# A change to a kernel

A Trainium2 kernel in raw Bass. Each change is traced through the code before it is run; then its result is given, and at the end why.

## The inputs

From the reference program:

~~~python
D_MODEL = 1024
BATCH = 1
SEQ = 512
DEPTH = 2
CHUNK = 64
EPS = 1e-6
D_RNN = 1536
RNN_BLOCKS = 16
BLOCK_W = D_RNN // RNN_BLOCKS
CONV_WIDTH = 4
LRU_C = 8.0
HEAD_DIM = 64
N_Q_HEADS = D_MODEL // HEAD_DIM
N_KV_HEADS = 2
GROUP = N_Q_HEADS // N_KV_HEADS
WINDOW = 128
WINDOW_CHUNKS = WINDOW // CHUNK
KEYS_PER_BLOCK = WINDOW_CHUNKS * CHUNK
NEG_INF = -1e30
D_FF = ((8 * D_MODEL // 3 + 255) // 256) * 256
kernel_name = "yoco_rglru_swa_sink_alibi_sandwich"
_drawn_inputs = setup_inputs
def setup_inputs(seed: int = 0) -> dict:
    key = jax.random.key(seed)
    ks = jax.random.split(key, 24)
    n_a = DEPTH // 2
    n_b = DEPTH - n_a
    f32 = jnp.float32
    nrm = lambda k, shape, fan: jax.random.normal(k, shape, f32) * fan ** -0.5
    gain = lambda k, shape: 1.0 + 0.05 * jax.random.normal(k, shape, f32)
    a0 = jax.random.uniform(ks[9], (n_a, D_RNN), f32, 0.9, 0.999)
    sig = a0 ** (1.0 / LRU_C)
    return {
        "x": jax.random.normal(ks[0], (BATCH, SEQ, D_MODEL), f32),
        "a_w_in": nrm(ks[1], (n_a, D_MODEL, 2 * D_RNN), D_MODEL),
        "a_conv_w": nrm(ks[2], (n_a, CONV_WIDTH, D_RNN), CONV_WIDTH),
        "a_conv_b": 0.01 * jax.random.normal(ks[3], (n_a, D_RNN), f32),
        "a_w_rg": nrm(ks[4], (n_a, RNN_BLOCKS, BLOCK_W, BLOCK_W), BLOCK_W),
        "a_b_rg": 0.01 * jax.random.normal(ks[5], (n_a, RNN_BLOCKS, BLOCK_W), f32),
        "a_w_ig": nrm(ks[6], (n_a, RNN_BLOCKS, BLOCK_W, BLOCK_W), BLOCK_W),
        "a_b_ig": 0.01 * jax.random.normal(ks[7], (n_a, RNN_BLOCKS, BLOCK_W), f32),
        "a_lam": jnp.log(sig / (1.0 - sig)),
        "a_w_out": nrm(ks[8], (n_a, D_RNN, D_MODEL), D_RNN),
        "kv_norm": gain(ks[10], (D_MODEL,)),
        "w_kv": nrm(ks[11], (D_MODEL, 2 * N_KV_HEADS * HEAD_DIM), D_MODEL),
        "b_w_q": nrm(ks[12], (n_b, D_MODEL, N_Q_HEADS * HEAD_DIM), D_MODEL),
        "b_sinks": jax.random.normal(ks[13], (n_b, N_Q_HEADS), f32),
        "b_w_o": nrm(ks[14], (n_b, N_Q_HEADS * HEAD_DIM, D_MODEL), N_Q_HEADS * HEAD_DIM),
        "ffn_w_gu": nrm(ks[15], (DEPTH, D_MODEL, 2 * D_FF), D_MODEL),
        "ffn_w_down": nrm(ks[16], (DEPTH, D_FF, D_MODEL), D_FF),
        "mix_pre": gain(ks[17], (DEPTH, D_MODEL)),
        "mix_post": gain(ks[18], (DEPTH, D_MODEL)),
        "ffn_pre": gain(ks[19], (DEPTH, D_MODEL)),
        "ffn_post": gain(ks[20], (DEPTH, D_MODEL)),
    }
def setup_inputs(seed=0):
    import zlib
    import numpy as np
    out = dict(_drawn_inputs(seed))
    spreads = {}
    factors = {'a_b_rg': 23.658, 'a_b_ig': 8.0}
    for name, (base, spread) in spreads.items():
        noise = np.random.default_rng([zlib.crc32(name.encode()), seed]).standard_normal(out[name].shape)
        drawn = base * np.exp(spread * noise) if base else spread * noise
        out[name] = __import__('jax').numpy.asarray(drawn.astype(out[name].dtype))
    for name, factor in factors.items():
        out[name] = (out[name] * factor).astype(out[name].dtype)
    return out
~~~

## The kernel

This version passes the check below. Parts that the changes do not touch are left out, as marked.

~~~python
import concourse.bass as bass
from concourse import mybir
from contextlib import ExitStack
F32 = mybir.dt.float32
F32R = mybir.dt.float32r
BF16 = mybir.dt.bfloat16
I32 = mybir.dt.int32
ALU = mybir.AluOpType
ACT = mybir.ActivationFunctionType
AX = mybir.AxisListType
P = 128
D, S, R, FF = 1024, 512, 1536, 2816
DC, RC, FC = D // P, R // P, FF // P
TC = S // P
BW = 96
HD, HEADS, CHUNK = 64, 16, 64
EPS = 1e-6
MASKED = 1e33
W_COLS = 1024
T_IN = 0
T_OUT = T_IN + 32
T_GU = [T_OUT + RC, 0]
T_DN = [T_GU[0] + 2 * FC, 0]
T_KV = T_DN[0] + FC
T_K, T_V = T_KV, T_KV + 2
T_Q = T_KV + 2
Q_TILE = [T_KV + 1, T_KV + 3] + [T_Q + m for m in range(2, DC)]
T_O = T_Q + DC
T_GU[1] = T_O + DC
T_DN[1] = T_GU[1] + 2 * FC
T_END = T_DN[1] + FC
LAST_K = 4
RI_AT = [0, 256, 640 - 128]
RI_COLS = 896
R_TILE, I_TILE = 6, 7
R_CONV_W, R_CONV_B, R_BRG, R_BIG, R_LAM, R_KV, R_Q, R_ROWS = 0, 48, 60, 72, 84, 96, 104, 112
START_PARTS = [(0, 0, 4), (0, 4, 8), (1, 0, 4), (1, 4, 8), (2, 0, 8), (3, 0, 8)]
PLAIN = 3
# ... lines 39 to 45 stand in the diff
C0, CP = 4, 6
CK = 2 * CP
PHASES = [1, 2, 6, 3, 7, 5, 4]
UNITS = [(q, u) for q in PHASES for u in ((2, 0, 1) if q == 4 else (0, 1, 2))]
SUMS = [("S1", 0), ("S3", 0), ("S2", 0), ("T3", 0), ("T2", 0), ("T3", 1), ("T2", 1), ("T3", 2), ("T2", 2),
        ("T4", 0), ("T4", 1), ("S4", 0), ("T4", 2), ("T1", 0), ("T1", 1), ("T1", 2)]
FIXES = ["C11", "D", "C12", "C12X", "X", "C21"]
# ... lines 53 to 57 left out
def early_place(t):
    for first in (T_GU[0], T_KV, T_GU[1]):
# ... lines 60 to 62 left out
def own_raw(t):
    return t - T_Q - 2 if T_Q + 2 <= t < T_O else None
def raw_before(t):
    t -= 4
    while t >= 0 and (is_gate_tile(t) or own_raw(t) is not None or chunk_place(t) in range(4, CK)):
# ... lines 68 to 74 stand in the diff
        n += 16 * dmas_of(t)
        t = raw_before(t)
    return n
def pair_of_seven(t):
    for f in range(2):
        p = t - T_GU[f]
# ... lines 81 to 88 left out
def chunk_of(t):
    return 0 if t < T_GU[1] else 1
def upto(t):
    return sum(pair_of_seven(i) is None and chunk_place(i) is None for i in range(t + 1))
def unit(f, q, u=None):
    return len(UNITS) * f + max(i for i, at in enumerate(UNITS) if at[0] == q and u in (None, at[1])) + 1
def summed(f, name, u=0):
    return len(SUMS) * f + SUMS.index((name, u)) + 1
def fixed(f, name):
    return len(FIXES) * f + FIXES.index(name) + 1
def plain_row(f, k):
# ... lines 100 to 108 stand in the diff
    def inc(self, ins):
        ins.then_inc(self.sem, 1)
        self.n += 1
        return self.n
def trunk(nc, x, a_w_in, a_conv_w, a_conv_b, a_w_rg, a_b_rg, a_w_ig, a_b_ig, a_lam, a_w_out,
          kv_norm, w_kv, b_w_q, b_sinks, b_w_o, ffn_w_gu, ffn_w_down,
          mix_pre, mix_post, ffn_pre, ffn_post, out):
    at = {"top": (nc.sbuf_base + 511) // 512 * 512}
    def sb(name, shape, dt=F32, offset=None):
        n = 2 if dt == BF16 else 4
        for d in shape[1:]:
            n *= d
        if offset is None:
            offset = at["top"]
            at["top"] += (n + 31) // 32 * 32
        at[name] = offset
        return nc.alloc_sbuf_tensor_at(name, shape, dt, offset=offset)
    h = sb("h", [P, TC, D])
    x_hi = sb("x_hi", [P, DC, S], F32R)
    x_lo = sb("x_lo", [P, DC, S], F32R)
    raw = sb("raw", [P, 4, W_COLS])
    w_hi = sb("w_hi", [P, 4, W_COLS], F32R)
    w_lo = sb("w_lo", [P, 4, W_COLS], F32R)
# ... lines 132 to 135 left out
    junk = sb("junk", [P, D], BF16)
# ... lines 137 to 143 left out
    rnn = sb("rnn", [P, R_ROWS])
# ... lines 145 to 151 left out
    sinks = sb("sinks", [P, DC, TC, 2])
# ... lines 153 to 163 left out
    root2 = sb("root2", [P, S], F32, at["junk"])
# ... lines 165 to 176 left out
    m1 = sb("m1", [P, HS])
    m7 = sb("m7", [P, HS])
    u2 = sb("u2", [P, HS])
    at["top"] = at["up"]
    s1_f = sb("s1_f", [P, CP, HS])
# ... lines 182 to 187 stand in the diff
    hr = sb("hr", [P, 2, W_COLS], F32, at["hid"])
    s1_r = sb("s1_r", [P, CP, HS], F32R, at["up"])
    hid_r = sb("hid_r", [P, FC, S], F32R, at["hid"])
    early_hi = sb("early_hi", [P, 2, W_COLS], F32R, at["t_lo"])
    early_lo = sb("early_lo", [P, 2, W_COLS], F32R, at["t_lo"] + 8 * W_COLS)
    early_kv_hi = sb("early_kv_hi", [P, 2, W_COLS], F32R, at["hid"])
    early_kv_lo = sb("early_kv_lo", [P, 2, W_COLS], F32R, at["hid"] + 8 * W_COLS)
    x_f = sb("x_f", [P, DC, S], F32, at["hid"] + 4 * S * (FC - 2 * DC))
    t_f = sb("t_f", [P, 4, DC // 2, HS], F32, at["hid"] + 4 * S * (FC - DC))
    at["top"] = U
    o_hi = sb("o_hi", [P, DC, S], F32R)
    o_lo = sb("o_lo", [P, DC, S], F32R)
# ... lines 200 to 212 left out
    raw_q67 = sb("raw_q67", [P, 2, W_COLS])
    end_b = at["top"]
    raw_q25 = sb("raw_q25", [P, 4, W_COLS], F32, at["o_lo"])
    assert max(end_a, end_f, end_b) <= nc.sbuf_usable_end, (end_a, end_f, end_b, nc.sbuf_usable_end)
    win_v = a_w_in[0].rearrange("(k p) (g m c) -> p k g m c", p=P, g=2, c=P)
    wout_v = a_w_out[0].rearrange("(k p) n -> k p n", p=P)
    gu_v = [ffn_w_gu[f].rearrange("(k p) (u m c) -> p k u m c", p=P, u=2, c=P) for f in range(2)]
    dn_v = [ffn_w_down[f].rearrange("(k p) n -> k p n", p=P) for f in range(2)]
    kv_v = w_kv.rearrange("(k p) (u n) -> p k u n", p=P, u=2)
# ... lines 222 to 227 stand in the diff
    gain_pre = [ffn_pre[0:1, :], None, ffn_pre[1:2, :]]
    last_tile = [T_OUT + RC - 1, T_DN[0] + FC - 1, T_O + DC - 1, T_DN[1] + FC - 1]
    with ExitStack() as ctx:
        ps = ctx.enter_context(nc.psum_tensor("ps", [P, 8, S], F32))
# ... lines 232 to 235 left out
        def halves(t):
            i = early_place(t)
            if i is None:
                return w_hi[:, t % 4, :], w_lo[:, t % 4, :]
            if t >= T_KV and t < T_GU[1]:
                return early_kv_hi[:, i, :], early_kv_lo[:, i, :]
            return early_hi[:, i, :], early_lo[:, i, :]
        def raw_of(t):
            i = own_raw(t)
            if i is None:
                return raw[:, t % 4, :]
            return raw_q25[:, i, :] if i < 4 else raw_q67[:, i - 4, :]
        def turned_in(t):
            return ps[:, 2 * t:2 * t + 2, :].rearrange("p b (k n) -> p (b k) n", n=P)
        early_tok, late_tok = slice(0, HS), slice(HS, S)
# ... lines 251 to 264 left out
        def chunk_b(q, u):
            tile, cols = {1: (upper, left), 2: (lower, left), 6: (upper, left), 3: (lower, right), 7: (upper, right),
                          5: (lower, right), 4: (lower, left)}[q]
            return tile[u][:, :, cols]
        def chunk_a(q, u):
            if q == 5:
                return s1_f[:, 2 * u:2 * u + 2, :]
            rows, tok = {1: (first_rows, early_tok), 2: (second_rows, early_tok), 6: (first_rows, early_tok),
                         3: (second_rows, early_tok), 7: (first_rows, late_tok), 4: (second_rows, late_tok)}[q]
            return rows(u, tok)
        def pair_of_tokens(ring, place):
            return ring[:, place, :].rearrange("p (a n) -> p a n", n=HS)
# ... lines 277 to 282 left out
        def chunk_a_lo(q, u):
# ... lines 284 to 289 left out
            rows, tok = {6: (first_rows, early_tok), 3: (second_rows, early_tok), 7: (first_rows, late_tok),
                         4: (second_rows, late_tok)}[q]
            return rows(u, tok, hid_r)
        def pair_of_weights(ring, place):
            return ring[:, place, :].rearrange("p (a n) -> p a n", n=S)
        def chunk_b_hi(q, u):
            if PHASES.index(q) % 2 == 0 and u < 2:
                return x_hi[:, 4 * u:4 * u + 2, :]
            return pair_of_weights(w_hi, 1 + u if PHASES.index(q) % 2 else 0)
        def chunk_b_lo(q, u):
            if PHASES.index(q) % 2 == 0 and u < 2:
                return x_hi[:, 4 * u + 2:4 * u + 4, :]
            return pair_of_weights(w_lo, 1 + u if PHASES.index(q) % 2 else 0)
# ... lines 303 to 306 left out
        def sem(name):
            return ctx.enter_context(nc.semaphore(name))
# ... lines 309 to 313 left out
        raw_landed = [sem(f"raw_landed{s}") for s in range(4)]
        own_landed = [sem(f"own_landed{i}") for i in range(DC - 2)]
# ... lines 316 to 321 left out
        unit_done = sem("unit_done")
# ... lines 323 to 329 left out
        fixes_done = sem("fixes_done")
# ... lines 331 to 335 left out
        pool_steps = sem("pool_steps")
        params_ready = sem("params_ready")
        rows_ready = sem("rows_ready")
        rnn_ready = sem("rnn_ready")
# ... lines 340 to 346 stand in the diff
        acc_ready = sem("acc_ready")
        sq_ready = sem("sq_ready")
        std_ready = sem("std_ready")
        h_ready = sem("h_ready")
# ... lines 351 to 410 left out
        hid_ready = sem("hid_ready")
# ... lines 412 to 444 left out
        def _(sp):
            def raw_free(t):
                last = raw_before(t)
                if last < 0:
                    return
                if pair_of_seven(last) is not None:
                    f, c = pair_of_seven(last)
                    sp.wait_ge(s4_ready, SEVEN * f + c + 1)
                elif chunk_place(last) is not None:
                    sp.wait_ge(b_low_ready, unit(chunk_of(last), 7, chunk_place(last) // 2))
                else:
                    sp.wait_ge(w_lo_ready, upto(last))
            def chunks(t, src):
                raw_free(t)
                dst = raw[:, t % 4, :].rearrange("p (k n) -> p k n", n=P)
                sp.dma_start(dst, src).then_inc(raw_landed[t % 4], 16)
            def rows(t, src):
                raw_free(t)
                sp.dma_start(raw[:, t % 4, :], src).then_inc(raw_landed[t % 4], 16)
# ... lines 464 to 467 left out
            def load_gates(t):
                g, which = t // 8, t % 8 - R_TILE
                if g == 0:
                    sp.wait_ge(zero_ready, 1)
                else:
                    sp.wait_ge(w_lo_ready, t - 8 + 1)
# ... lines 474 to 477 left out
            def load_gains(b):
                if b == 0:
                    sp.wait_ge(w_lo_ready, T_OUT)
                else:
                    sp.wait_ge(h_ready, TC * b)
                sp.dma_start(gpost[:, :], gain_post[b].broadcast_to([P, D])).then_inc(post_landed, 16)
                if b == 0 or b == 2:
                    if b == 2:
                        sp.wait_ge(hn_ready, TC)
                    sp.dma_start(gpre[:, :], gain_pre[b].broadcast_to([P, D])).then_inc(pre_landed, 16)
            def load_x(c):
                sp.dma_start(h[:, c, :], x[0, c * P:(c + 1) * P, :]).then_inc(x_landed[c], 16)
# ... lines 490 to 496 left out
            sp.dma_start(r_rows[0:48, :], a_conv_w[0].rearrange("w (c p) -> (w c) p", p=P)).then_inc(params_landed, 16)
            for row, v in ((R_CONV_B, a_conv_b[0]), (R_BRG, a_b_rg[0].rearrange("n c -> (n c)")),
                           (R_BIG, a_b_ig[0].rearrange("n c -> (n c)")), (R_LAM, a_lam[0])):
                sp.dma_start(r_rows[row:row + 12, :], v.rearrange("(c p) -> c p", p=P)).then_inc(params_landed, 16)
            for row, v in ((R_KV, kv_norm), (R_Q, mix_pre[1])):
                sp.dma_start(r_rows[row:row + 8, :], v.rearrange("(c p) -> c p", p=P)).then_inc(params_landed, 16)
            sp.dma_start(sinks_in[:, :], b_sinks[0:1, :].broadcast_to([P, HEADS])).then_inc(params_landed, 16)
# ... lines 504 to 508 left out
            for k in range(RC):
                rows(T_OUT + k, wout_v[k])
                if k == 4:
                    load_gains(0)
            def load_ffn(f):
                for p in range(2 * FC):
                    chunks(T_GU[f] + p, gu_v[f][:, :, p % 2, p // 2, :])
                    if p == 10:
                        load_gains(2 * f + 1)
                def chunk_row(k):
                    p = k - C0 - 4
                    if p == 0:
                        sp.wait_ge(lo_4, SEVEN * (f + 1))
                    elif p == 2:
                        sp.wait_ge(p3_done, SEVEN * (f + 1))
                    elif p == 6:
                        sp.wait_ge(hidlo_ready, plain_row(f, C0 - 1) + 1)
                    sp.dma_start(chunk_raw(k), dn_v[f][k]).then_inc(chunk_landed[p], 16)
                for k in range(C0 + 2):
                    rows(T_DN[f] + k, dn_v[f][k])
                chunk_row(C0 + 4)
                chunk_row(C0 + 5)
                for k in range(C0 + 2, C0 + 4):
                    rows(T_DN[f] + k, dn_v[f][k])
                for k in range(C0 + 6, C0 + CK):
# ... lines 534 to 563 stand in the diff
                for g in range(2):
                    sp.dma_start(raw[HD * g:HD * g + HD, t % 4, :], o_v[g, m, :, :]).then_inc(raw_landed[t % 4], 16)
                if m == 0:
                    load_gains(2)
            load_ffn(1)
            for t in range(TC - 1):
                sp.wait_ge(h_ready, 3 * TC + t + 1)
                sp.dma_start(out[0, t * P:(t + 1) * P, :], h[:, t, :]).then_inc(out_stored, 16)
            for half in range(2):
                sp.wait_ge(h_ready, 4 * TC + half)
                cols = slice(half * S, half * S + S)
                sp.dma_start(out[0, S - P:S, cols], h[:, TC - 1, cols]).then_inc(out_stored, 16)
            sp.wait_ge(out_stored, 16 * (TC + 1))
        @block.gpsimd
        def _(pool):
# ... lines 579 to 587 left out
            for n in range(HEADS):
                nc.gpsimd.memset(slopes[:, n:n + 1], -(2.0 ** (-8.0 * (n + 1) / HEADS)))
            nc.gpsimd.iota(dist_i[:, :], pattern=[[-1, WIN]], base=CHUNK, channel_multiplier=1)\
                .then_inc(consts_ready, 1)
# ... lines 592 to 615 stand in the diff
            nc.gpsimd.memset(k_lo[:, 0:CHUNK].bitcast(F32), 0.0).then_inc(kpad_ready, 1)
        @block.scalar
        def _(act):
            def split_hi(t):
                if t >= T_END:
                    return
# ... lines 622 to 629 stand in the diff
                    if t < T_KV:
                        act.wait_ge(ylo_ready, RC)
                    elif t < T_GU[1]:
                        act.wait_ge(hidlo_ready, plain_row(0, C0 - 1) + 1)
                        act.wait_ge(unit_done, unit(0, 4))
                    else:
                        act.wait_ge(o_ready, PAIRS_H)
                elif t >= 4 and pair_of_seven(t - 4) is not None:
                    f = pair_of_seven(t - 4)[0]
                    act.wait_ge([p2_done, p6_done, p3_done, p5_done][t % 4], SEVEN * (f + 1))
                elif t >= 4 and chunk_place(t - 4) is not None:
                    f, i = chunk_of(t), t % 4
                    act.wait_ge(unit_done, unit(f, 4, 2) if i == 0 else unit(f, 5, i - 1))
                elif t >= 4:
# ... lines 644 to 646 left out
                else:
                    nc.scalar.copy(halves(t)[0], raw_of(t)).then_inc(w_hi_ready, 1)
            def root_mean_square(n, src):
                nc.scalar.activation(junk[:, :], src, ACT.Square, scale=D ** -0.5, accum_out=ss[:, n:n + 1])\
# ... lines 651 to 785 left out
                x_high(b, 2)
                pre(b, 3)
                split_hi(n + 4)
                x_high(b, 3)
# ... lines 790 to 795 stand in the diff
                def token_sum_high(i):
                    act.wait_ge(t_ready, 4 * f + T_ORDER.index(i) + 1)
                    dst = t_hi[:, 2 * i:2 * i + 2, :].rearrange("p a (b n) -> p (a b) n", n=HS)
                    nc.scalar.copy(dst, t_f[:, i, :, :]).then_inc(thi_ready, 1)
                def landed(c):
                    for t in (T + 2 * (PLAIN + c), T + 2 * (PLAIN + c) + 1):
                        act.wait_ge(raw_landed[t % 4], raw_count(t))
                def a_high(c):
                    t = T + 2 * (PLAIN + c)
                    act.wait_ge(raw_landed[t % 4], raw_count(t))
# ... lines 806 to 822 left out
                def a22_high(c):
                    t = T + 2 * (PLAIN + c) + 1
                    act.wait_ge(raw_landed[t % 4], raw_count(t))
# ... lines 826 to 837 left out
                def keep_p1(c):
# ... lines 839 to 841 left out
                    nc.scalar.copy(m1[:, :], ps[:, 3 * (c % 2), 0:HS]).then_inc(m1_ready, 1)
                def keep_p7(c):
# ... lines 844 to 846 left out
                    nc.scalar.copy(m7[:, :], ps[:, 3 * (c % 2) + 1, 0:HS]).then_inc(m7_ready, 1)
                def keep_p1_p6(c):
# ... lines 849 to 851 left out
                    nc.scalar.copy(u2[:, :], ps[:, 3 * (c % 2), 0:HS]).then_inc(u2_ready, 1)
                def silu_11(c):
                    act.wait_ge(c11_ready, n0 + c + 1)
                    first = hid[:, PLAIN + c, 0:HS]
                    nc.scalar.activation(first, first, ACT.Silu).then_inc(silu11, 1)
                def silu_12(c):
                    act.wait_ge(p3_done, n0 + c + 1)
                    nc.scalar.activation(hid[:, PLAIN + c, HS:], ps[:, 3 * (c % 2), 0:HS], ACT.Silu).then_inc(silu_ready, 1)
                def hid_high(k):
                    act.wait_ge(hid_ready, FC * f + k + 1)
# ... lines 862 to 864 left out
                    elif k < C0 + CK + 2:
                        act.wait_ge(tiles_done, upto(T_DN[f] + i))
                    else:
                        act.wait_ge(unit_done, unit(f, 5 if i != 4 else 4))
                    nc.scalar.copy(t_hi[:, i, :], hid[:, k, :]).then_inc(hidhi_ready, 1)
                def chunk_a_high(q, u):
                    if q == 1:
                        act.wait_ge(hid_ready, FC * (f + 1))
                        act.wait_ge(p3_done, n0 + SEVEN)
                    elif q == 2:
                        if u > 0:
                            act.wait_ge(tiles_done, upto(T_DN[f] + u - 1))
                    else:
                        act.wait_ge(unit_done, unit(f, {6: 1, 3: 1, 7: 2, 5: 2, 4: 6}[q], u))
                        act.wait_ge(sums_ready, summed(f, {6: "S2", 3: "S4", 7: "S3", 5: "S1", 4: "S1"}[q]))
                    nc.scalar.copy(chunk_a_hi(q, u), chunk_a(q, u)).then_inc(a_high_ready, 1)
                def chunk_b_high(q, u):
                    if q == 1:
# ... lines 883 to 886 left out
                        for t in (T_DN[f] + C0 + 2 * u, T_DN[f] + C0 + 2 * u + 1):
                            if u < 2:
                                act.wait_ge(raw_landed[t % 4], raw_count(t))
                            else:
                                act.wait_ge(chunk_landed[t - T_DN[f] - C0 - 4], 16 * (f + 1))
                    elif q == 2:
# ... lines 893 to 895 left out
                    else:
                        act.wait_ge(unit_done, unit(f, {6: 1, 3: 2, 7: 6, 5: 3, 4: 7}[q], u))
# ... lines 898 to 902 left out
                        if at[0] == q:
                            chunk_b_high(*at)
                            chunk_a_high(*at)
                def keep_base():
                    act.wait_ge(base_done, f + 1)
                    act.wait_ge(hid_ready, FC * (f + 1))
                    for t in range(2):
                        ins = nc.scalar.copy([keep_b0, keep_b1][t][:, :], c22[t])
                    ins.then_inc(base_kept, 1)
                def keep_1():
                    act.wait_ge(unit_done, unit(f, 1))
                    for t in range(2):
                        ins = nc.scalar.copy(keep_m[:, t, :], c22[t])
                    ins.then_inc(p1_kept, 1)
                def keep_6():
                    act.wait_ge(unit_done, unit(f, 6))
# ... lines 919 to 921 left out
                def keep_7(t):
                    act.wait_ge(fixes_done, fixed(f, "C11"))
                    if t == 0:
                        act.wait_ge(p7_half, f + 1)
                    else:
                        act.wait_ge(unit_done, unit(f, 7))
                    nc.scalar.copy(keep_m[:, t, :], c22[t]).then_inc(p7_kept, 1)
                def keep_5():
                    act.wait_ge(fixes_done, fixed(f, "C12"))
                    act.wait_ge(unit_done, unit(f, 5))
                    for t in range(2):
                        ins = nc.scalar.copy(keep_u[:, t, :], c22[t])
                    ins.then_inc(p5_kept, 1)
# ... lines 935 to 947 left out
                for c in range(SEVEN - 1):
# ... lines 949 to 957 left out
                    silu_11(c)
                    if c > 0:
                        silu_12(c - 1)
# ... lines 961 to 966 stand in the diff
                keep_p7(c)
                hid_high(0)
                keep_p1_p6(c)
# ... lines 970 to 991 left out
                chunk_high(7)
                keep_6()
                chunk_high(5)
# ... lines 995 to 1005 stand in the diff
                hid_high(k + 3)
                for k in range(C0 + CK, FC - LAST_K):
                    split_hi(T_DN[f] + k + 3)
# ... lines 1009 to 1011 left out
            act.wait_ge(tiles_done, upto(T_KV))
            act.wait_ge(kpad_ready, 1)
            nc.scalar.mul(k_hi[:, CHUNK:], bank(0), HD ** -0.5).then_inc(khi_ready, 1)
            split_hi(T_Q + 2)
            def q_high(m):
                act.wait_ge(tiles_done, upto(Q_TILE[m]))
# ... lines 1018 to 1021 left out
            split_hi(T_Q + 3)
            nc.scalar.activation(std[:, 35:36], eps[:, 0:1], ACT.Exp)
            act.wait_ge(tiles_done, upto(T_V))
            for g in range(2):
                head = slice(HD * g, HD * g + HD)
                ins = nc.scalar.copy(v_diag[head, :, g, :], ps[head, 2, :].rearrange("p (c n) -> p c n", n=CHUNK))
            ins.then_inc(vdiag_ready, 1)
            split_hi(T_Q + 4)
# ... lines 1030 to 1040 left out
            def divided(m):
                act.wait_ge(den_ready, m + 1)
                for j in range(TC):
                    n = 2 * j + 1
                    ins = nc.scalar.mul(s_sb[:, m % 2, j, :, 1, :], s_sb[:, m % 2, j, :, 1, :], sm[:, m % 2, 5, n:n + 1])
# ... lines 1046 to 1092 left out
        def _(dve):
# ... lines 1094 to 1097 left out
            def split_lo(t):
# ... lines 1099 to 1106 left out
                else:
                    hi, lo = halves(t)
                    v.tensor_tensor(lo, raw_of(t), hi.bitcast(F32), ALU.subtract).then_inc(w_lo_ready, 1)
# ... lines 1110 to 1113 left out
            def x_low(b, t):
                dve.wait_ge(xhi_ready, TC * b + t + 1)
                cols = slice(t * P, (t + 1) * P)
                v.tensor_tensor(x_lo[:, :, cols], turned_in(t), x_hi[:, :, cols].bitcast(F32), ALU.subtract)\
                    .then_inc(xlo_ready, 1)
            def normalise_x(i):
# ... lines 1120 to 1126 left out
                cols = slice(k0 * P, k1 * P)
                v.scalar_tensor_tensor(out=work[:, t % 2, cols], in0=h[:, t, cols], scalar=r, in1=acc(3)[:, cols],
                                       op0=ALU.mult, op1=ALU.mult).then_inc(first_hn, 1)
# ... lines 1130 to 1146 left out
            v.tensor_copy(rnn[:, :], ps[:, 3, 0:R_ROWS]).then_inc(rnn_ready, 1)
# ... lines 1148 to 1181 left out
            def with_gate(g):
                for j in range(3):
                    dve.wait_ge(ti_ready, 3 * g + j + 1)
                    v.scalar_tensor_tensor(out=t_i[:, j, :], in0=t_i[:, j, :], scalar=1.0, in1=xc[:, j, :],
                                           op0=ALU.add, op1=ALU.mult).then_inc(gated_xc, 1)
# ... lines 1187 to 1197 left out
            def gated_state(g, j):
# ... lines 1199 to 1201 left out
                v.tensor_tensor(t_i[:, j, :], t_i[:, j, :], gate[:, c % 4, :], ALU.mult).then_inc(y_ready, 1)
# ... lines 1203 to 1273 left out
            def after_pre(b, t):
# ... lines 1275 to 1277 left out
                if b == 1:
                    v.tensor_scalar(work[:, 1, :], h[:, t, :], r, None, ALU.mult).then_inc(hn_ready, 1)
# ... lines 1280 to 1282 left out
                v.scalar_tensor_tensor(out=work[:, 1, :], in0=h[:, t, :], scalar=r, in1=gpre[:, :], op0=ALU.mult,
                                       op1=ALU.mult).then_inc(hn_ready, 1)
# ... lines 1285 to 1304 left out
            def ffn(f):
                T, n0 = T_GU[f], SEVEN * f
                def gated(n):
                    dve.wait_ge(tiles_done, upto(T + 2 * n + 1))
                    dve.wait_ge(silu_ready, FC * f + n + 1)
                    v.tensor_tensor(hid[:, n, :], hid[:, n, :], bank(2 * n % 8 + 1), ALU.mult).then_inc(hid_ready, 1)
# ... lines 1311 to 1324 left out
                def token_sum_low(i):
                    dve.wait_ge(thi_ready, 4 * f + T_ORDER.index(i) + 1)
# ... lines 1327 to 1336 left out
                def weight_sums(c):
                    for u in range(2):
                        dve.wait_ge(raw_landed[tile_of(c, u) % 4], raw_count(tile_of(c, u)))
# ... lines 1340 to 1374 left out
                def up_1(c):
                    dve.wait_ge(p4_done, n0 + c + 1)
                    dve.wait_ge(u2_ready, n0 + c + 1)
                    if c >= 2:
                        dve.wait_ge(hid_ready, FC * f + PLAIN + c - 1)
                    v.tensor_tensor(up[:, c % 2, 0:HS], ps[:, 3 * (c % 2) + 1, 0:HS], u2[:, :], ALU.add)\
                        .then_inc(c21_ready, 1)
                def up_2(c):
                    dve.wait_ge(p5_done, n0 + c + 1)
                    dve.wait_ge(m7_ready, n0 + c + 1)
                    v.tensor_tensor(up[:, c % 2, HS:], ps[:, 3 * (c % 2), 0:HS], m7[:, :], ALU.add).then_inc(c22_ready, 1)
                def gated_seven(c):
# ... lines 1387 to 1390 left out
                    v.tensor_tensor(hid[:, n, :], hid[:, n, :], up[:, c % 2, :], ALU.mult).then_inc(hid_ready, 1)
# ... lines 1392 to 1398 left out
                def chunk_a_low(q, u):
                    dve.wait_ge(a_high_ready, unit(f, q, u))
                    v.tensor_tensor(chunk_a_lo(q, u), chunk_a(q, u), chunk_a_hi(q, u).bitcast(F32), ALU.subtract)                        .then_inc(a_low_ready, 1)
                def chunk_b_low(q, u):
                    dve.wait_ge(b_high_ready, unit(f, q, u))
# ... lines 1404 to 1409 left out
                def chunk_t3_t2(u):
                    for p in (2 * u, 2 * u + 1):
                        if u == 2:
                            dve.wait_ge(chunk_landed[p - 4], 16 * (f + 1))
                        else:
                            dve.wait_ge(raw_landed[p], raw_count(T_DN[f] + C0 + p))
                        dve.wait_ge(chunk_landed[p + 2], 16 * (f + 1))
                    chunk_sum(upper[u][:, :, right], lower[u][:, :, right], upper[u][:, :, right], ALU.subtract)
                    dve.wait_ge(b_low_ready, unit(f, 1, u))
                    dve.wait_ge(sums_ready, summed(f, "T3", u))
                    chunk_sum(upper[u][:, :, left], upper[u][:, :, right], upper[u][:, :, left], ALU.add)
                def chunk_t4(u):
                    dve.wait_ge(sums_ready, summed(f, "T2", u))
                    dve.wait_ge(b_low_ready, unit(f, 2, u))
                    chunk_sum(lower[u][:, :, left], lower[u][:, :, left], upper[u][:, :, left], ALU.subtract)
                def chunk_t1(u):
                    dve.wait_ge(sums_ready, summed(f, "T2", u))
                    dve.wait_ge(b_low_ready, unit(f, 3, u))
                    chunk_sum(lower[u][:, :, right], lower[u][:, :, right], upper[u][:, :, left], ALU.subtract)
                def chunk_ahead():
                    a11, a12 = all_rows(C0, early_tok), all_rows(C0 + CP, early_tok)
                    a21, a22 = all_rows(C0, late_tok), all_rows(C0 + CP, late_tok)
                    dve.wait_ge(hid_ready, FC * (f + 1))
# ... lines 1433 to 1439 left out
                    dve.wait_ge(a_low_ready, unit(f, 1))
# ... lines 1441 to 1449 left out
                    dve.wait_ge(a_low_ready, unit(f, 2))
# ... lines 1451 to 1454 left out
                def fix_c11():
                    dve.wait_ge(p1_kept, f + 1)
                    dve.wait_ge(unit_done, unit(f, 2))
                    for t in range(2):
                        ins = v.tensor_tensor(c11[t], c11[t], keep_m[:, t, :], ALU.add)
                    ins.then_inc(fixes_done, 1)
                def fix_c12():
                    dve.wait_ge(p6_kept, f + 1)
                    dve.wait_ge(p7_kept, 2 * f + 2)
                    v.tensor_tensor(keep_u[:, :, :], keep_u[:, :, :], keep_m[:, :, :], ALU.subtract).then_inc(fixes_done, 1)
                    dve.wait_ge(fixes_done, fixed(f, "D"))
                    dve.wait_ge(unit_done, unit(f, 3))
                    for t in range(2):
                        ins = v.tensor_tensor(c12[t], c12[t], keep_u[:, t, :], ALU.add)
                    ins.then_inc(fixes_done, 1)
                def fix_c21():
                    dve.wait_ge(unit_done, unit(f, 4))
                    for t in range(2):
                        ins = v.tensor_tensor(c21[t], c21[t], keep_m[:, t, :], ALU.add)
                    ins.then_inc(fixes_done, 1)
                def fix_c22():
# ... lines 1476 to 1478 left out
                    ins.then_inc(fixes_done, 1)
# ... lines 1480 to 1482 left out
                    ins.then_inc(fixes_done, 1)
# ... lines 1484 to 1563 left out
            v.scalar_tensor_tensor(out=k_lo[:, CHUNK:], in0=bank(0), scalar=HD ** -0.5, in1=k_hi[:, CHUNK:].bitcast(F32),
                                   op0=ALU.mult, op1=ALU.subtract).then_inc(klo_ready, 1)
# ... lines 1566 to 1656 left out
            for half in range(2):
                dve.wait_ge(last_sq, half + 1)
                cols = slice(half * S, half * S + S)
# ... lines 1660 to 1663 left out
            for half in range(2):
                cols = slice(half * S, half * S + S)
                v.scalar_tensor_tensor(out=h[:, TC - 1, cols], in0=work[:, 1, cols], scalar=r, in1=h[:, TC - 1, cols],
                                       op0=ALU.mult, op1=ALU.add).then_inc(h_ready, 1)
        @block.tensor
        def _(pe):
# ... lines 1670 to 1675 left out
            def columns(t, b, ks=range(DC), tok=slice(0, S)):
                hi, lo = halves(t)
                for k in ks:
                    cols = slice(k * P, k * P + P)
# ... lines 1680 to 1682 left out
            def rows(t, tok, hi, lo, first, final, halves=(0, 1)):
                for half in halves:
                    n = slice(half * S, half * S + S)
                    nc.tensor.matmul(bank(2 * tok + half), hi, w_hi[:, t % 4, n], start=first, stop=False,
                                     skip_group_check=True)
                    nc.tensor.matmul(bank(2 * tok + half), hi, w_lo[:, t % 4, n], start=False, stop=False,
                                     skip_group_check=True)
                for half in halves:
                    n = slice(half * S, half * S + S)
                    ins = nc.tensor.matmul(bank(2 * tok + half), lo, w_hi[:, t % 4, n], start=False, stop=final,
                                           skip_group_check=True)
                return ins
# ... lines 1695 to 1707 left out
            def chunk(f):
# ... lines 1709 to 1717 left out
                def unit_ready(q, u):
                    pe.wait_ge(a_low_ready, unit(f, q, u))
                    pe.wait_ge(b_low_ready, unit(f, q, u))
                def unit_by_unit(q):
                    for at in UNITS:
                        if at[0] == q:
# ... lines 1724 to 1727 left out
                            ins.then_inc(unit_done, 1)
# ... lines 1729 to 1740 left out
                for u in range(3):
                    one(7, u, 0, 1)
                    one(7, u, 1, 1).then_inc(unit_done, 1)
# ... lines 1744 to 1749 left out
                for u in range(3):
                    one(5, u, 0, 1)
                    one(5, u, 1, 1).then_inc(unit_done, 1)
                unit_by_unit(4)
            def behind_chunk(f, k, first_tile, hi, lo, k_ready):
                tile_ready(first_tile + k)
                k_ready(k)
                for half, toks, fix in ((0, (0, 1), "C11"), (1, (0, 1), "C12X"), (1, (2, 3), "X"), (0, (2, 3), "C21")):
                    pe.wait_ge(fixes_done, fixed(f, fix))
# ... lines 1759 to 1791 left out
            def drain(b, t, ks, first_tile, n_tiles, hi, lo, k_ready):
# ... lines 1793 to 1854 left out
            def first_half(i):
                tile_ready(i)
                for part in range(2):
                    pe.wait_ge(first_lo, 3 + part)
                    columns(i, i, range(4 * part, 4 * part + 4), slice(0, S // 2))
            def very_first_half():
# ... lines 1861 to 1863 left out
                for part in range(2):
                    ks = range(4 * part, 4 * part + 4)
                    pe.wait_ge(first_hi, 3 + part)
# ... lines 1867 to 1871 left out
                    pe.wait_ge(first_lo, 3 + part)
# ... lines 1873 to 1897 left out
            def block_gates(g):
# ... lines 1899 to 1901 left out
                def part(which, k, m, rows, n, last):
                    cols = slice(RI_AT[k] + P * m, RI_AT[k] + P * m + P)
# ... lines 1904 to 1906 left out
                for m, which in ((0, 0), (1, 0), (0, 1), (1, 1), (2, 0), (2, 1)):
# ... lines 1908 to 1910 left out
                    cols = slice(RI_AT[m] + P * m, RI_AT[m] + P * m + P)
# ... lines 1912 to 1948 left out
            def ffn(f):
# ... lines 1950 to 1955 left out
                def quarter(b, slot, col, x_at, first):
                    for j in range(DC // 2):
                        cols = slice(col + j * P, col + j * P + P)
# ... lines 1959 to 1970 left out
                def t_part(i):
                    def at(j):
                        cols = slice(HS * (j % 2), HS * (j % 2) + HS)
                        return t_hi[:, 2 * i + j // 2, cols], t_lo[:, 2 * i + j // 2, cols]
                    return at
                def t_made(c, i):
                    if c == 0:
                        pe.wait_ge(tlo_ready, 4 * f + T_LOW_ORDER.index(i) + 1)
# ... lines 1979 to 1982 left out
                def seven(c):
                    X = 3 * (c % 2)
# ... lines 1985 to 2061 left out
            def turn_p(m):
# ... lines 2063 to 2069 left out
                def turn_part(c, rows, j, part):
                    n = rows.stop - rows.start
                    col = (c // 2) * P + (CHUNK if n == CHUNK and rows.start == 0 else 0)
# ... lines 2073 to 2163 left out
~~~

## The check

Each version is built for the chip and then run in the instruction-level simulator with its race detector on. The run must end, and the outputs must be finite and agree with the reference within bounds. A version can fail by a data race, a semaphore race, a deadlock, NaN or inf, wrong values, a read of memory that it has not written, or a refusal by the build. The simulator fills memory that was never written with NaN and refuses most reads of bytes that still belong to an earlier tile. The race detector takes semaphore waits and drains, with what follows from them, as order. Queue order serves between TensorE's matmuls and transposes, except in the row-tile case below; on another engine it does not order a compute instruction's write after an earlier compute instruction's read, whatever the distance. It also counts as data races, when nothing orders them, two engines on one PSUM bank and 32-partition quadrant, reads included; two matmuls from different row tiles of one tiling mode into one bank and quadrant; and two Pool instructions in which different Q7 cores both read or both write the same 16 partitions, the cores being counted from each operand's start partition. A wait on an engine's compute instruction covers its earlier compute instructions. Most reads of SBUF or PSUM bytes last written under another tensor's name are refused, padding included.

## Change 1, to the kernel above

~~~diff
--- before.py
+++ after.py
@@ -39,7 +39,6 @@
 SEVEN = FC - PLAIN
 HS, HW = S // 2, W_COLS // 2
 HID_RING = 8
-OWN_LOADS = {19: 6, 20: 7, 21: 2}
 AT_T3, AT_T2, AT_T4, AT_T1 = 0, 1, 2, 3
 T_ORDER = [AT_T3, AT_T1, AT_T2, AT_T4]
 T_LOW_ORDER = [AT_T3, AT_T2, AT_T4, AT_T1]
@@ -68,7 +67,7 @@
         t -= 4
     return t
 def dmas_of(t):
-    return 2 if T_KV <= t < T_GU[1] and t not in (T_K, T_V) else 1
+    return 2 if T_O <= t < T_GU[1] else 1
 def raw_count(t):
     n = 0
     while t >= 0:
@@ -100,9 +99,12 @@
     return (FC - CK) * f + (k if k < C0 else k - CK)
 def hid_place(k):
     return k if k < C0 else [2, 3, 0, 1, 7, 4][k - C0 - CK]
-def scaled_index(t):
-    order = [Q_TILE[6], Q_TILE[7], Q_TILE[2], T_K, Q_TILE[0], Q_TILE[3], T_V, Q_TILE[1], Q_TILE[4], Q_TILE[5]]
-    return order.index(t)
+SCALED = [T_K, Q_TILE[0], T_V, Q_TILE[1], Q_TILE[6], Q_TILE[7], Q_TILE[2], Q_TILE[3], Q_TILE[4], Q_TILE[5]]
+PARTS = 2 * len(SCALED)
+PART_RING = 3
+PARTS_OF_PAIR = [[], [0], [1], [2], [3, 4], [5], [6], [7], [8, 9], [10], [11], [12], [13, 14], [15], [16], [17], [18, 19], []]
+def part_count(i):
+    return sum(16 if SCALED[n // 2] in (T_K, T_V) else 32 for n in range(i % PART_RING, i + 1, PART_RING))
 class Count:
     def __init__(self, sem):
         self.sem, self.n = sem, 0
@@ -182,6 +184,9 @@
     keep_u = sb("keep_u", [P, 2, S])
     keep_b1 = sb("keep_b1", [P, S])
     end_f = at["top"]
+    part_0 = sb("part_0", [P, S], F32, at["junk"])
+    part_12 = sb("part_12", [P, 2, S], F32, at["u2"] + 4 * HS)
+    part = [part_0[:, :], part_12[:, 0, :], part_12[:, 1, :]]
     keep_b0 = sb("keep_b0", [P, S], F32, at["junk"])
     keep_m = sb("keep_m", [P, 2, S], F32, at["gpre"])
     xr = sb("xr", [P, 4, W_COLS], F32, at["x_lo"])
@@ -222,6 +227,7 @@
     q_v = b_w_q[0].rearrange("(k p) (g m d) -> p k g m d", p=P, g=2, d=HD)
     o_v = b_w_o[0].rearrange("(g m d) n -> g m d n", g=2, d=HD)
     rg_v = [w[0].rearrange("(g b) c d -> c b g d", b=4) for w in (a_w_rg, a_w_ig)]
+    scaled = nc.dram_tensor("scaled_kv_q", (len(SCALED), P, W_COLS), F32).ap()
     ri_parts = [(0, 0, 96, 0, 0), (1, 0, 32, 0, 96), (1, 32, 64, 1, 0), (2, 0, 64, 1, 64), (2, 64, 32, 2, 0),
                 (3, 0, 96, 2, 32)]
     gain_post = [mix_post[0:1, :], ffn_post[0:1, :], mix_post[1:2, :], ffn_post[1:2, :]]
@@ -340,7 +346,9 @@
         gain_spread = sem("gain_spread")
         lam_exp = sem("lam_exp")
         lam_abs = sem("lam_abs")
-        raw_scaled = sem("raw_scaled")
+        part_landed = [sem(f"part_landed{i}") for i in range(PART_RING)]
+        part_stored = [sem(f"part_stored{i}") for i in range(PART_RING)]
+        part_scaled = sem("part_scaled")
         w_hi_ready = sem("w_hi_ready")
         w_lo_ready = sem("w_lo_ready")
         tiles_done = sem("tiles_done")
@@ -534,30 +542,20 @@
                     chunk_row(k)
                 for k in range(C0 + CK, FC):
                     rows(T_DN[f] + k, dn_v[f][k])
-                    if f == 0 and k in OWN_LOADS:
-                        load_own_queries(OWN_LOADS[k])
-            def load_queries(m):
+            def scaled_rows(t):
+                rows(t, scaled[SCALED.index(t)])
+            def load_own_queries(m):
                 t = Q_TILE[m]
-                raw_free(t)
-                for g in range(2):
-                    dst = raw_of(t).rearrange("p (k n) -> p k n", n=P)[:, :, HD * g:HD * g + HD]
-                    sp.dma_start(dst, q_v[:, :, g, m, :]).then_inc(raw_landed[t % 4], 16)
-            def load_own_queries(m):
-                sp.wait_ge(unit_done, unit(0, 4))
-                if m >= 6:
-                    sp.wait_ge(fixes_done, fixed(0, "X"))
-                i = own_raw(Q_TILE[m])
-                for g in range(2):
-                    dst = raw_of(Q_TILE[m]).rearrange("p (k n) -> p k n", n=P)[:, :, HD * g:HD * g + HD]
-                    sp.dma_start(dst, q_v[:, :, g, m, :]).then_inc(own_landed[i], 16)
+                sp.dma_start(raw_of(t), scaled[SCALED.index(t)]).then_inc(own_landed[own_raw(t)], 16)
             load_ffn(0)
-            chunks(T_K, kv_v[:, :, 0, :])
-            load_queries(0)
-            load_own_queries(3)
-            chunks(T_V, kv_v[:, :, 1, :])
-            load_queries(1)
-            load_own_queries(4)
-            load_own_queries(5)
+            for i in range(PART_RING):
+                sp.wait_ge(part_stored[i], 16 * len(range(i, PARTS, PART_RING)))
+            for t in range(T_KV, T_Q + 2):
+                scaled_rows(t)
+            sp.wait_ge(unit_done, unit(0, 4))
+            sp.wait_ge(fixes_done, fixed(0, "X"))
+            for m in range(2, DC):
+                load_own_queries(m)
             for m in range(DC):
                 t = T_O + m
                 raw_free(t)
@@ -592,24 +590,29 @@
             pool.wait_ge(w_hi_ready, 1)
             nc.gpsimd.tensor_tensor(w_lo[:, 0, :], raw[:, 0, :], w_hi[:, 0, :].bitcast(F32), ALU.subtract)\
                 .then_inc(w_lo_ready, 1)
-            def scale_rows(t):
-                if own_raw(t) is None:
-                    pool.wait_ge(raw_landed[t % 4], raw_count(t))
-                else:
-                    pool.wait_ge(own_landed[own_raw(t)], 32)
-                col = R_KV if t in (T_K, T_V) else R_Q
-                tile = raw_of(t).rearrange("p (k n) -> p k n", n=P)
-                gains = rnn[:, col:col + DC].rearrange("p (k o) -> p k o", o=1).broadcast_to([P, DC, P])
-                nc.gpsimd.tensor_tensor(tile, tile, gains, ALU.mult).then_inc(raw_scaled, 1)
-            for m in (6, 7, 2):
-                scale_rows(Q_TILE[m])
-            scale_rows(T_K)
-            scale_rows(Q_TILE[0])
-            scale_rows(Q_TILE[3])
-            scale_rows(T_V)
-            scale_rows(Q_TILE[1])
-            for m in (4, 5):
-                scale_rows(Q_TILE[m])
+            def load_part(i):
+                t, ks = SCALED[i // 2], slice(4 * (i % 2), 4 * (i % 2) + 4)
+                place = part[i % PART_RING].rearrange("p (k n) -> p k n", n=P)
+                landed = part_landed[i % PART_RING]
+                if t in (T_K, T_V):
+                    nc.gpsimd.dma_start(place, kv_v[:, ks, int(t == T_V), :]).then_inc(landed, 16)
+                    return
+                for g in range(2):
+                    nc.gpsimd.dma_start(place[:, :, HD * g:HD * g + HD], q_v[:, ks, g, Q_TILE.index(t), :])\
+                        .then_inc(landed, 16)
+            def store_part(i):
+                pool.wait_ge(part_scaled, i + 1)
+                cols = slice(S * (i % 2), S * (i % 2) + S)
+                nc.gpsimd.dma_start(scaled[SCALED.index(SCALED[i // 2]), :, cols], part[i % PART_RING])\
+                    .then_inc(part_stored[i % PART_RING], 16)
+            pool.wait_ge(hid_ready, 2)
+            for i in range(PART_RING):
+                load_part(i)
+            for i in range(PARTS):
+                store_part(i)
+                if i + PART_RING < PARTS:
+                    pool.wait_ge(part_stored[i % PART_RING], 16 * (i // PART_RING + 1))
+                    load_part(i + PART_RING)
             pool.wait_ge(tiles_done, upto(T_DN[0] + FC - 1))
             nc.gpsimd.memset(v_diag[:, :, :, :], 0.0)
             nc.gpsimd.memset(k_hi[:, 0:CHUNK].bitcast(F32), 0.0)
@@ -622,8 +625,8 @@
                 if is_gate_tile(t):
                     which = t % 8 - R_TILE
                     act.wait_ge(ri_landed[which], 96 * (t // 8 + 1))
-                elif T_KV <= t < T_O:
-                    act.wait_ge(raw_scaled, scaled_index(t) + 1)
+                elif own_raw(t) is not None:
+                    act.wait_ge(own_landed[own_raw(t)], 16)
                 else:
                     act.wait_ge(raw_landed[t % 4], raw_count(t))
                 if early_place(t) is not None:
@@ -790,6 +793,13 @@
             boundary(0)
             def ffn(f):
                 T, n0 = T_GU[f], SEVEN * f
+                def scale_part(i):
+                    act.wait_ge(part_landed[i % PART_RING], part_count(i))
+                    col = (R_KV if SCALED[i // 2] in (T_K, T_V) else R_Q) + 4 * (i % 2)
+                    for k in range(4):
+                        chunk = part[i % PART_RING][:, k * P:k * P + P]
+                        ins = nc.scalar.mul(chunk, chunk, rnn[:, col + k:col + k + 1])
+                    ins.then_inc(part_scaled, 1)
                 def silu(n):
                     act.wait_ge(tiles_done, upto(T + 2 * n))
                     nc.scalar.activation(hid[:, n, :], bank(2 * n % 8), ACT.Silu).then_inc(silu_ready, 1)
@@ -961,6 +971,9 @@
                     s4_high(c)
                     a22_high(c + 1)
                     s1_high(c + 1)
+                    if f == 0:
+                        for i in PARTS_OF_PAIR[c]:
+                            scale_part(i)
                 c = SEVEN - 1
                 keep_p1(c)
                 split_hi(T_DN[f])
@@ -995,11 +1008,11 @@
                 for t in range(2):
                     keep_7(t)
                 chunk_high(4)
+                keep_5()
                 k = C0 + CK
                 split_hi(T_DN[f] + k)
                 hid_high(k)
                 split_hi(T_DN[f] + k + 1)
-                keep_5()
                 hid_high(k + 1)
                 split_hi(T_DN[f] + k + 2)
                 hid_high(k + 2)
~~~

### Trace

1. Hunks, in order.
- `OWN_LOADS` goes. `dmas_of` gives 2 only for `T_O <= t < T_GU[1]`.
- `SCALED`, `PARTS` = 20, `PART_RING` = 3, `PARTS_OF_PAIR` and `part_count` replace `scaled_index`.
- New SBUF names: `part_0` at `junk`, and `part_12` at `at["u2"] + 4 * HS`.
- New DRAM scratch `scaled`. New semaphores `part_landed[3]`, `part_stored[3]`, `part_scaled`; `raw_scaled` goes.
- SP: `scaled_rows` and `load_own_queries` now read `scaled`, after waits on `part_stored`.
- Pool: the multiplies go; it now loads and stores 20 parts by DMA.
- ACT: `split_hi` waits on `own_landed` 16 or `raw_landed`; `scale_part` is added inside the pair loop of `ffn(0)`; `keep_5()` moves ahead of `split_hi(T_DN[f] + k)`.

2. Landing counts for the tiles. T_K, Q_TILE[0], T_V and Q_TILE[1] are T_KV to T_KV+3, each now one DMA by `rows`. T_KV+4 to T_O-1 are own tiles, one DMA of 16 each into `own_landed`. `dmas_of` returns 1 for the first four and 2 for the T_O tiles, whose `for g in range(2)` loads issue two. The counts agree with `raw_count`.

3. Landing counts for the parts. Parts 0 and 1 are T_K, 2 and 3 are Q_TILE[0], 4 and 5 are T_V. Slot 0: part 0 adds 16, and part 3 adds 32 by two DMAs. `part_count(3)` = 48, the full total. Slot 1: part 1 adds 16 and part 4 adds 16, so 32. The last, part 19, sits in slot 1 with every earlier part of 1, 4, 7, ... counted. Could two loads on one semaphore meet an early wait? The next load into a slot comes only after `pool.wait_ge(part_stored[i % PART_RING], 16 * (i // PART_RING + 1))`, which follows the scaling, and each ACT wait asks for every increment issued so far. That closes the partial-count question.

4. Ring order. Pool starts after `hid_ready` 2, loads 0, 1, 2, then stores 0 after `part_scaled` 1, waits slot 0 at 16 and loads 3. At i = 10 it waits slot 1 at 16*4 = 64 (stores 1, 4, 7, 10) and loads 13. At i = 16 it waits slot 1 at 96 and loads 19. At i = 17, 18, 19 the test `i + PART_RING < PARTS` fails (20, 21, 22), so Pool issues those three stores and never waits for them.

5. ACT side. SEVEN = 22 - 3 = 19, so the loop runs c = 0 to 17, and `PARTS_OF_PAIR` has 18 entries. c = 1 scales part 0, c = 4 scales 3 and 4, c = 16 scales 18 and 19, and c = 17 scales none. All 20 are scaled in order, so `part_scaled` i + 1 names part i. No cycle: after its wait for `hid_ready` 2, Pool's ring waits only on ACT and its own DMAs, and ACT's part waits need only loads that follow `hid_ready` 2 or earlier stores.

6. `scale_part` operands: ACT reads and writes fp32 SBUF with a [P,1] pointer scale, which the ScalarE page allows. Columns: R_KV or R_Q plus 4*(i % 2) plus k matches the `ks` slice of `load_part`. The gain rows come from `rnn`; ACT's own wait for `rnn_ready` is on no printed line, so nothing rests on it.

7. Scratch DRAM. SP waits slots 0, 1, 2 at 16*7, 16*7, 16*6, the full counts, before the first `scaled_rows`. Every store adds 16 there, so the read of `scaled` comes after all its writes, and both column halves of each row were written. This DRAM access is closed by `sp.wait_ge(part_stored[i], 16 * len(range(i, PARTS, PART_RING)))`.

8. The start of the aliases. `junk` is [P, 1024] bf16 = 2048 bytes; `part_0` is [P, 512] fp32 = 2048 bytes. ACT's Square into `junk` in the boundary comes ahead of its silu work, and the `hid_ready` that Pool waits for follows from `silu_ready`. So the earlier ACT writes of `junk` are ordered before the first load. The bytes after `u2` were used under names whose lines are left out.

9. The end of the aliases. `keep_b0` is also [P, S] fp32 at `at["junk"]`: exactly the bytes of `part_0`. Its writer is ACT, in `keep_base`: `nc.scalar.copy([keep_b0, keep_b1][t][:, :], c22[t])`. The last user of `part_0` is part 18 (18 % 3 = 0), scaled at c = 16 and then read by `store_part(18)`. Is that DMA read finished before `keep_base` writes? `keep_base` waits `base_done` f + 1 and `hid_ready` FC*(f + 1). Those are PE and DVE progress; neither engine waits on `part_stored`.

10. Indirect order, tested. `part_stored` is a new semaphore, so unchanged unseen lines cannot wait on it. Its waits are Pool's, up to store 16 (step 4), and SP's, after `load_ffn(0)`. What SP issues after its wait is T_KV onwards and the own tiles. ACT meets those loads in `split_hi(T_KV)`, later than the chunk phase to which `keep_base` belongs; all of FFN 0's down rows, to T_DN[0]+21, were issued before SP's wait. ACT's `part_scaled` increment orders the scaling before the store, not the store before a later ACT write. The Trainium skill's page on DMA engines says the full completion semaphore is the ordering an author has for a DMA; here no path leads from it to ACT. The read of part 18 and the write of `keep_b0` are unordered.

11. `part_12` likewise. Its place relative to `keep_u` and `keep_b1` depends on the bytes between `up` and `m1`, left out. With `up` [P, 2, S] just before `m1`, it spans `up`+7168 to `up`+11264, below `end_f` at `up`+12288, and covers parts of `keep_u` (6144 to 10240) and `keep_b1`. Store 17 would then race with `keep_base`, and stores 17 and 19 with `keep_6` and `keep_5`, too. Moving `keep_5` adds no wait on the stores.

12. Remaining: own loads wait `unit_done` unit(0, 4) and `fixes_done` X before writing `raw_q25` and `raw_q67`, the same guards as before for 6 and 7 and stricter for the rest. No fault shows there.

13. Weighing. Counts and ring close. The unordered pair on the `junk` bytes exists on every schedule as far as waits go. In time the store probably ends a pair or more ahead, so values would survive, but the detector counts order by waits. A data race between the store of part 18 and `keep_base` is the expected first failure.

Verdict before the run: it fails with a data race (chance of passing: 12 in 100).

### Result

The version failed with a data race.

~~~text
RaceCondition: Single-core race (core 0)
WRITE(keep_b0_103) without proper synchronization with prior op READ(part_0_101) that updates part_stored0 to 112, but this WRITE only waited on part_stored0 >= 96. The prior op is SDMA packets on SWDGE queue 0 (qPoolDynamic) engines 0,1,2,3,4,5,6,7,8,9,10,11,12,13,14,15 (#54 on engine 0).
Prior Instruction I-708 :  PL DMACopy wait:S[part_scaled]>=19 out=[dt.float32@scaled_kv_q_set+1179648:[[1024, 128], [1, 512]]] in=[dt.float32@part_0_101_set:[[512, 128], [1, 512]]] queue=qPoolDynamic mode=Copy oob_is_err=True cce_op=AluOpType.bypass single_packet=False ant_dge_precooked=False  update:S[part_stored0]+=16
Current Instruction I-1830 : ACT TensorCopy wait:S[hid_ready]>=22 out=[dt.float32@keep_b0_103_set:[[512, 128], [1, 512]]] in=[dt.float32@ps_set+2560:[[4096, 128], [1, 512]]] 
~~~

## Trying a fix

Step 9 found this pair: I-708 is the store of part 18, taking `part_stored0` to 112, while I-1830 in `keep_base` has only 96 behind it. ACT needs the full counts 112, 112 and 96 on the three slots, which also covers step 11's bytes.

~~~diff
--- before.py
+++ after.py
@@ -915,4 +915,7 @@
                             chunk_a_high(*at)
                 def keep_base():
+                    if f == 0:
+                        for i in range(PART_RING):
+                            act.wait_ge(part_stored[i], 16 * len(range(i, PARTS, PART_RING)))
                     act.wait_ge(base_done, f + 1)
                     act.wait_ge(hid_ready, FC * (f + 1))
~~~

Each wait asks for a slot's full total, so all three buffers are read out before `keep_b0` or `keep_b1` is written; `keep_u` follows on ACT if `keep_base` comes first, as is likely. The stores need only scalings that ACT issued at c = 16 or before, so no cycle arises. Two risks remain: the moved `keep_5()` could meet a left-out DVE order and deadlock, and left-out users of the `part_12` bytes could race. Chance of passing: 77 in 100.

The patched version passed the check.

The run confirms that the three waits order the ring's last stores before `keep_base` and that the moved `keep_5()` brings no deadlock; it was not run on a chip. The patch cures the fault and keeps the change. It gives up only the overlap of the copies with stores still in flight. The waits on slots 1 and 2, which rest on left-out layout lines, were not tested alone.

## Why change 1 failed

The rule comes from the message and from the DMA engines page of the Trainium skill: a DMA's full completion semaphore, waited for directly or through a chain of waits, orders the reuse of its buffer after it. Before the change `keep_base` had the same waits, but no part DMA read those bytes, so nothing was missing.

On a chip a late DMA read could store `keep_b0` values into `scaled`, so the hazard is real; whether the timing ever allows it is not run.

The trace in hindsight. Steps 9 and 10 decided it: the shared `junk` bytes, then no path from `part_stored0` at its full 112 to `keep_base`. Step 4's unawaited stores 17 to 19 agree with the message. Step 11 named a second race, in `part_12`: store 17 against `keep_base`, and stores 17 and 19 against `keep_6` and `keep_5`; it rested on left-out layout lines. The message does not name it, and the patched version's waits on all three slots order it if it exists. Step 6's open `rnn_ready` question, and the alias bytes after `u2` in step 8, are settled for the simulator by the patched version. Step 13's guess that values would survive in time is not run.

To carry over. When a staging ring fed and drained by DMA is laid over a buffer that is later written, check that the later write is ordered, by its own wait or through a chain of waits, after the last store of every slot that shares its bytes, since the ring's own waits stop at the last reload.
